# A change to a kernel

A Trainium2 kernel in Tile for eight cores. Each change is traced through the code before it is run; then its result is given, and at the end why.

## The inputs

From the reference program:

~~~python
D_MODEL = 1024
BATCH = 1
SEQ = 1024
DEPTH = 1
CHUNK = 64
Q_BLOCK = 128
HEAD_DIM = 64
FOX_HEADS = 8
SB_HEADS = 8
FOX_WIDTH = FOX_HEADS * HEAD_DIM
SB_WIDTH = SB_HEADS * HEAD_DIM
MIX_WIDTH = FOX_WIDTH + SB_WIDTH
IN_SPLITS = (FOX_WIDTH, FOX_WIDTH, FOX_WIDTH, FOX_WIDTH, FOX_HEADS,
             SB_WIDTH, SB_WIDTH, SB_WIDTH, SB_WIDTH)
IN_WIDTH = 4 * FOX_WIDTH + FOX_HEADS + 4 * SB_WIDTH
DEEPNORM_ALPHA = (2.0 * DEPTH) ** 0.25
DEEPNORM_BETA = (8.0 * DEPTH) ** -0.25
LN_EPS = 1e-5
kernel_name = "hybrid_fox_stickbreaking_deepnorm_adaln"
_drawn_inputs = setup_float32
def setup_float32(seed: int = 0) -> dict:
    key = jax.random.key(0)
    ks = jax.random.split(key, 16)
    x = jax.random.normal(ks[0], (BATCH, SEQ, D_MODEL), jnp.float32)
    c = jax.random.normal(ks[1], (BATCH, D_MODEL), jnp.float32)
    w_ada = jax.random.normal(ks[2], (DEPTH, D_MODEL, 3 * D_MODEL), jnp.float32) * (0.5 * D_MODEL ** -0.5)
    b_ada = 0.02 * jax.random.normal(ks[3], (DEPTH, 3 * D_MODEL), jnp.float32)
    col_scale = []
    for idx, w in enumerate(IN_SPLITS):
        is_value = idx in (2, 6)
        col_scale.append(jnp.full((w,), DEEPNORM_BETA if is_value else 1.0, jnp.float32))
    col_scale = jnp.concatenate(col_scale)
    w_in = jax.random.normal(ks[4], (DEPTH, D_MODEL, IN_WIDTH), jnp.float32) * (D_MODEL ** -0.5) * col_scale
    b_f = 2.0 + 0.5 * jax.random.normal(ks[5], (DEPTH, FOX_HEADS), jnp.float32)
    w_out = jax.random.normal(ks[6], (DEPTH, MIX_WIDTH, D_MODEL), jnp.float32) * (MIX_WIDTH ** -0.5) * DEEPNORM_BETA
    ln_g = 1.0 + 0.02 * jax.random.normal(ks[7], (DEPTH, D_MODEL), jnp.float32)
    ln_b = 0.02 * jax.random.normal(ks[8], (DEPTH, D_MODEL), jnp.float32)
    return {"x": x, "c": c, "w_ada": w_ada, "b_ada": b_ada, "w_in": w_in, "b_f": b_f,
            "w_out": w_out, "ln_g": ln_g, "ln_b": ln_b}
def setup_float32(seed=0):
    import zlib
    import numpy as np
    out = dict(_drawn_inputs(seed))
    spreads = {}
    factors = {'b_ada': 8.0, 'b_f': 64.0, 'ln_g': 8.19, 'ln_b': 8.56}
    for name, (base, spread) in spreads.items():
        noise = np.random.default_rng([zlib.crc32(name.encode()), seed]).standard_normal(out[name].shape)
        drawn = base * np.exp(spread * noise) if base else spread * noise
        out[name] = __import__('jax').numpy.asarray(drawn.astype(out[name].dtype))
    for name, factor in factors.items():
        out[name] = (out[name] * factor).astype(out[name].dtype)
    return out
def setup_inputs():
    return {k: jnp.asarray(v).astype(jnp.bfloat16) for k, v in setup_float32(0).items()}
~~~

## The kernel

This version passes the check below. Lines that stand in the diff are not repeated here, as marked.

~~~python
import contextlib
from concourse import mybir
import concourse.bass as bass
from concourse import dve_ops
from concourse.masks import make_identity
F32 = mybir.dt.float32
BF = mybir.dt.bfloat16
AF = mybir.ActivationFunctionType
ALU = mybir.AluOpType
ALPHA = 2.0 ** 0.25
EPS = 1e-5
NEG = -1e30
GROUPS = [list(range(8))]
PIECES = [(0, 512), (512, 768), (768, 1024)]
def input_shard_spec():
    cores = ("core_a", "core_b", "hbm")
    return {"c": (None, cores), "w_ada": (None, cores, None)}
def kernel(tc, ins, outs):
    nc = tc.nc
    ET = mybir.EngineType
    pid = nc.sync.partition_id()
    with contextlib.ExitStack() as es:
        sb = es.enter_context(tc.sbuf_pool(name="sb", bufs=1))
        pa = es.enter_context(tc.psum_pool(name="pa", bufs=2))
        pb = es.enter_context(tc.psum_pool(name="pb", bufs=3))
        pc = es.enter_context(tc.psum_pool(name="pc", bufs=1))
        es.enter_context(tc.manual_schedule(engines={ET.PE, ET.Activation, ET.DVE, ET.SP, ET.Pool}))
        _body(tc, nc, ins, outs[0], pid, sb, pa, pb, pc, es)
def _body(tc, nc, ins, out, pid, sb, pa, pb, pc, es):
    x, c, w_ada, b_ada = ins["x"], ins["c"], ins["w_ada"], ins["b_ada"]
    w_in, b_f, w_out = ins["w_in"], ins["b_f"], ins["w_out"]
    ln_g, ln_b = ins["ln_g"], ins["ln_b"]
    V, A, G, PE, SP = nc.vector, nc.scalar, nc.gpsimd, nc.tensor, nc.sync
    def T(shape, dt, name):
        return sb.tile(shape, dt, name=name)
    def PA(name, dt=F32):
        return pa.tile([128, 2, 512], dt, name=name, tag="A")
    def PB(name, dt=F32):
        return pb.tile([128, 512], dt, name=name, tag="B")
    def PC(name, dt=F32):
        return pc.tile([128, 512], dt, name=name, tag="C")
    def after(ins_, on):
        tc.add_manual_dep(ins_.ins, on.ins.name,
                          mybir.DependencyInfo(mybir.DependencyClass.Sync, mybir.DependencyReason.DATA), reason="queue order")
    def mm(out_, lhsT, rhs, start, stop=True, skip=False, **kw):
        return PE.matmul(out_, lhsT=lhsT, rhs=rhs, start=start, stop=stop, skip_group_check=skip, **kw)
    ccol = T([128, 1], BF, "ccol")
    A.dma_start(out=ccol[:], in_=c[0:1, :].rearrange("o p -> p o"))
    bada = T([24, 128], BF, "bada")
    A.dma_start(out=bada[:], in_=b_ada[0].rearrange("(t p) -> t p", p=128))
    xm = T([128, 1024], BF, "xm")
    for i in range(2):
        SP.dma_start(out=xm[:, i * 512:(i + 1) * 512], in_=x[0, bass.ds(pid * 128, 128), i * 512:(i + 1) * 512])
    wa = T([128, 3072], BF, "wa")
    SP.dma_start(out=wa[:, 0:2048], in_=w_ada[0, :, 0:2048])
    W = T([128, 8, 513], BF, "W")
    goff = {0: (0, 2056), 1: (512, 2568), 2: (1536, 3592), 3: (1024, 3080)}
    def loadw(g):
        return [SP.dma_start(
            out=W[:, :, g * 128 + s * 64: g * 128 + (s + 1) * 64],
            in_=w_in[0, :, bass.ds(pid * 64 + goff[g][s], 64)].rearrange("(t p) c -> p t c", p=128)) for s in range(2)]
    loadw(3)
    SP.dma_start(out=W[:, :, 512:513], in_=w_in[0, :, bass.ds(pid + 2048, 1)].rearrange("(t p) c -> p t c", p=128))
    loadw(0)
    pieces = []
    for i, (a0, a1) in enumerate(PIECES):
        R = (a1 - a0) // 8
        nt = 128 // R
        pieces.append(dict(i=i, a0=a0, a1=a1, w=a1 - a0, h=a0 // 512, nj=a1 // 128, R=R, nt=nt, cw=1024 // nt,
                           Y=T([128, a1 - a0], BF, f"Y{i}"), ya=T([128, 8, R], BF, f"ya{i}"),
# ... lines 71 to 78 stand in the diff
    mh = T([128, 1], F32, "mh")
# ... lines 80 to 90 stand in the diff
            mm(d_[:], wrm[:, 0:128], wrm[:], True)
    th = T([128, 1], F32, "th")
    cs = T([128, 1], BF, "cs")
    A.activation(th[:], ccol[:], AF.Tanh, scale=0.5)
    tpc = PC("tpc", BF)
    PE.transpose(tpc[:, 0:24], bada[:], idb[0:24, 0:24])
# ... lines 97 to 106 stand in the diff
    st = T([128, 2, 6], F32, "st")
    mv = T([128, 2], F32, "mv")
    for i in range(2):
        V.bn_stats(st[:, i, :], xm[:, i * 512:(i + 1) * 512])
    V.bn_aggr(mv[:], st[:].rearrange("p a b -> p (a b)"))
    ve1 = T([128, 1], F32, "ve1")
    rs1 = T([128, 1], F32, "rs1")
    V.tensor_scalar(ve1[:], mv[:, 1:2], EPS, None, op0=ALU.add)
    G.tensor_tensor(rs1[:], ve1[:], mh[:], op=ALU.pow)
    pm = PC("pm")
    for j in range(16):
# ... lines 118 to 137 stand in the diff
    SP.dma_start(out=bfc[:], in_=b_f[0:1, bass.ds(pid, 1)].to_broadcast([128, 1]))
    SP.dma_start(out=wa[:, 2048:3072], in_=w_ada[0, :, 2048:3072])
    loadw(2)
    wo = T([128, 8, 1024], BF, "wo")
    wv = w_out[0].rearrange("(s r d) c -> s d r c", s=2, d=64)
    for s in range(2):
        SP.dma_start(out=wo[s * 64:(s + 1) * 64, :, :], in_=wv[s])
    lng, lnb = {}, {}
    for p in pieces:
        i, R, nt, cw = p["i"], p["R"], p["nt"], p["cw"]
        p["xr"] = T([128, cw], BF, f"xr{i}")
        for e in range(nt):
            SP.dma_start(out=p["xr"][e * R:(e + 1) * R, :], in_=x[0, bass.ds(pid * R + p["a0"], R), e * cw:(e + 1) * cw])
        if R not in lng:
            lng[R] = T([128, cw], BF, f"lng{R}")
            lnb[R] = T([128, cw], BF, f"lnb{R}")
            for e in range(nt):
                SP.dma_start(out=lng[R][e * R:(e + 1) * R, :], in_=ln_g[0:1, e * cw:(e + 1) * cw].to_broadcast([R, cw]))
                SP.dma_start(out=lnb[R][e * R:(e + 1) * R, :], in_=ln_b[0:1, e * cw:(e + 1) * cw].to_broadcast([R, cw]))
    rcv_col()
    for r_ in rcv_u:
        r_()
    msum = T([128, 16], F32, "msum")
    V.tensor_reduce(msum[:], allcol[:].rearrange("p r j -> p j r"), axis=mybir.AxisListType.X, op=ALU.add)
    sc1 = T([128, 8], F32, "sc1")
    V.scalar_tensor_tensor(sc1[:], msum[:, 8:16], 1.0, bT[:, 8:16], op0=ALU.add, op1=ALU.add)
# ... lines 164 to 259 stand in the diff
    V.memset(nlx[:, 0:1], 0.0)
# ... lines 261 to 294 stand in the diff
    G.tensor_copy(qf[0:64, :], qa[0:64, :])
    G.tensor_copy(qs[64:128, :], qa[64:128, :])
    G.tensor_copy(kf[0:64, :], ka[0:64, :])
    G.tensor_copy(ks[64:128, :], ka[64:128, :])
    pg = PC("pg")
# ... lines 300 to 306 stand in the diff
    G.affine_select(idf[:], idf[:], pattern=[[-1, 128]], compare_op=ALU.not_equal, fill=1.0, base=0, channel_multiplier=1)
    for R, m_ in pairM.items():
# ... lines 309 to 314 stand in the diff
    def gmm(h, ts):
# ... lines 316 to 351 stand in the diff
        mlv = ML[:, 4 * h:4 * h + 4, :]
        V.tensor_copy(mlv[:, :, 96], m)
        V.tensor_tensor(r1_[:], m, mlv[:, :, 96], op=ALU.subtract)
        V.tensor_copy(mlv[:, :, 97], r1_[:])
    def mrow(h):
# ... lines 357 to 369 stand in the diff
        started = set()
        for j in js:
            lo = max(j * 128 - h * 512, 0)
            for e in range(2):
                l2 = max(lo, e * 256)
                if l2 < (e + 1) * 256:
                    mm(sp[e * 64:e * 64 + 32, l2 - e * 256:256], selS[:, j, :], L[(h, j)][:, l2 - lo:(e + 1) * 256 - lo],
                       e not in started, skip=True, tile_position=(0, e * 64))
                    started.add(e)
        for e in range(2):
            A.copy(qs[0:8, h * 512 + e * 256:h * 512 + (e + 1) * 256], sp[e * 64:e * 64 + 8, 0:256])
# ... lines 381 to 424 stand in the diff
        n = q1 - q0
        diag = q0 == j * 128
        if j == 0:
            p["ofs"] = PB(f"ofs{i}")
            p["shared"] = p["w"] <= 256
            p["rs"] = p["ofs"][:, 256:512] if p["shared"] else PB(f"rs{i}")[:, :]
        sp = PA(f"se_{i}_{j}")
        lo = q0 - max(j * 128, h * 512)
        mm(sp[:, 0, 0:n], kf[:, j * 128:(j + 1) * 128], qf[:, q0:q1], True)
        mm(sp[:, 1, 0:n], ks[:, j * 128:(j + 1) * 128], qs[:, q0:q1], True)
        if diag:
            mm(sp[:, 0, 0:128], idb[:], mF[:], False, skip=True)
            mm(sp[:, 1, 0:128], idb[:], mS[:], False, skip=True)
        mm(sp[:, 1, 0:n], ntri[:], L[(h, j)][:, lo:lo + n], False, skip=True)
        Pw = T([128, 2, n], BF, f"Pw_{i}_{j}")
        A.activation(Pw[:], sp[:, :, 0:n], AF.Exp)
        p[j] = Pw
    def pv(p, j):
        Pw = p[j]
        lo, wd = max(j * 128, p["a0"]) - p["a0"], p["w"]
        ofs, rs = p["ofs"], p["rs"]
# ... lines 446 to 453 stand in the diff
        V.reciprocal(p["rc"][:], p["rs"][:, 0:nb])
    def fin2(p):
        i, wd, h = p["i"], p["w"], p["h"]
        go = p["a0"] - h * 512
        gg = gs[h]
        rb = p["rs"]
        for b in range(wd // 128):
# ... lines 461 to 467 stand in the diff
        p["op"] = op
        mm(op[:, 0:cw], idb[:], p["xr"][:], True, skip=True)
        for r in range(8):
            for e in range(nt):
                mm(op[e * R:(e + 1) * R, 0:cw], p["ya"][:, r, :], wg[r][:, e * cw:(e + 1) * cw], False, skip=True, tile_position=(0, e * R))
        st2 = T([128, 6], F32, f"st2{i}")
        mv2 = T([128, 2], F32, f"mv2{i}")
        V.bn_stats(st2[:], op[:, 0:cw])
        V.bn_aggr(mv2[:], st2[:])
        mq = T([128, 2], F32, f"mq{i}")
        V.tensor_copy(mq[:, 0:1], mv2[:, 0:1])
        V.scalar_tensor_tensor(mq[:, 1:2], mv2[:, 0:1], mv2[:, 0:1], mv2[:, 1:2], op0=ALU.mult, op1=ALU.add)
        p["mq"] = mq
    def ln2(p):
        i, R, nt, cw, op = p["i"], p["R"], p["nt"], p["cw"], p["op"]
        pp = op[:, cw:cw + 2] if cw < 512 else PA(f"pp{i}")[:, 0, 0:2]
        mm(pp, pairM[R][:], p["mq"][:], True)
        m_ = T([128, 2], F32, f"mm{i}")
        V.tensor_copy(m_[:], pp)
        va = T([128, 1], F32, f"va{i}")
        V.scalar_tensor_tensor(va[:], m_[:, 0:1], m_[:, 0:1], m_[:, 1:2], op0=ALU.mult, op1=ALU.subtract)
        ve = T([128, 1], F32, f"ve{i}")
        V.tensor_scalar(ve[:], va[:], -1.0, EPS / (ALPHA * ALPHA), op0=ALU.mult, op1=ALU.add)
        rs2 = T([128, 1], F32, f"rs2{i}")
        G.tensor_tensor(rs2[:], ve[:], mh[:], op=ALU.pow)
        t1 = T([128, cw], F32, f"t1{i}")
# ... lines 494 to 500 stand in the diff
    def tanhs():
        for h in range(2):
            tg = T([128, 512], F32, f"tg{h}")
# ... lines 504 to 533 stand in the diff
~~~

## The check

Each version is built for the chip and then run in the instruction-level simulator with its race detector on. The run must end, and the outputs must be finite and agree with the reference within bounds. A version can fail by a data race, a semaphore race, a deadlock, NaN or inf, wrong values, a read of memory that it has not written, or a refusal by the build. The simulator fills memory that was never written with NaN and refuses most reads of bytes that still belong to an earlier tile. Tile gives a tile its slot at its first write; tiles of one tag take their slots in the order in which the code first writes them, while other ready work may be reordered; a deadlock over slots is found when the kernel is built. The race detector takes semaphore waits and drains, with what follows from them, as order. Queue order serves between TensorE's matmuls and transposes, except in the row-tile case below; on another engine it does not order a compute instruction's write after an earlier compute instruction's read, whatever the distance. It also counts as data races, when nothing orders them, two engines on one PSUM bank and 32-partition quadrant, reads included; two matmuls from different row tiles of one tiling mode into one bank and quadrant; and two Pool instructions in which different Q7 cores both read or both write the same 16 partitions, the cores being counted from each operand's start partition. A wait on an engine's compute instruction covers its earlier compute instructions. Most reads of SBUF or PSUM bytes last written under another tensor's name are refused, padding included.

## Change 1, to the kernel above

~~~diff
--- before.py
+++ after.py
@@ -71,8 +71,8 @@
                            gat=T([128, 8, 1024 // nt], BF, f"gat{i}")))
     allcol = T([128, 8, 16], F32, "allcol")
     allgate = T([128, 8, 8], F32, "allgate")
-    uT = [T([128, 8, 4, 128], BF, f"uT{h}") for h in range(2)]
-    bufs = [allcol, uT[0], uT[1], allgate] + [p["ya"] for p in pieces] + [p["gat"] for p in pieces]
+    uT = [T([128, 8, 2, 128], BF, f"uT{h}") for h in range(4)]
+    bufs = [allcol, allgate] + uT + [p["ya"] for p in pieces] + [p["gat"] for p in pieces]
     idb = T([128, 128], BF, "idb")
     G.memset(idb[:], 0.0)
     G.affine_select(idb[:], idb[:], pattern=[[-1, 128]], compare_op=ALU.not_equal, fill=1.0, base=0, channel_multiplier=1)
@@ -80,11 +80,22 @@
     G.memset(mh[:], -0.5)
     cx = es.enter_context(tc.collective(replica_groups=GROUPS, shared_outs=[b_[:] for b_ in bufs], sems=len(bufs)))
     def exchange(k, src, **pat):
-        n_ = cx.remote_dma_broadcast_einops(bufs[k][:] if k not in (1, 2) else bufs[k][:].rearrange("p r t s -> p r (t s)"),
+        n_ = cx.remote_dma_broadcast_einops(bufs[k][:] if not 2 <= k < 6 else bufs[k][:].rearrange("p r t s -> p r (t s)"),
                                             src, remote_sem=cx.sems[k], **pat)
         return lambda: cx.wait_inc(cx.sems[k], n_, acquire=[bufs[k][:]])
     wrm = T([128, 512], BF, "wrm")
     V.memset(wrm[:], 0.0)
+    qa = T([128, 1024], BF, "qa")
+    ka = T([128, 1024], BF, "ka")
+    qf = T([128, 1024], BF, "qf")
+    kf = T([128, 1024], BF, "kf")
+    qs = T([128, 1024], BF, "qs")
+    ks = T([128, 1024], BF, "ks")
+    VV = T([128, 8, 128], BF, "VV")
+    ML = T([128, 8, 128], BF, "ML")
+    NL = T([128, 8, 128], BF, "NL")
+    for t_ in (ks[0:64, :], qf[64:128, :], kf[64:128, :], qs[0:64, :]):
+        V.memset(t_, 0.0)
     def warm(n, name):
         d_ = PC(name)
         for _ in range(n):
@@ -97,10 +108,9 @@
     V.scalar_tensor_tensor(cs[:], th[:], 1.0, ccol[:], op0=ALU.add, op1=ALU.mult)
     bT = T([128, 24], F32, "bT")
     V.tensor_copy(bT[:], tpc[:, 0:24])
+    warm(7, "warm0")
     ones64 = T([128, 64], BF, "ones64")
     G.memset(ones64[:], 1.0)
-    ones1 = T([1, 128], BF, "ones1")
-    G.memset(ones1[:], 1.0)
     selS = T([128, 8, 32], BF, "selS")
     G.memset(selS[:], 1.0)
     G.affine_select(selS[:], selS[:], pattern=[[1, 8], [-1, 32]], compare_op=ALU.is_gt, fill=0.0, base=0, channel_multiplier=0)
@@ -118,20 +128,21 @@
         mm(pm[:, j:j + 1], wa[:, j * 128:(j + 1) * 128], cs[:], True)
     nmr = T([128, 1], F32, "nmr")
     xn = T([128, 1024], BF, "xn")
-    xnT = [T([128, 512], BF, f"xnT{h}") for h in range(2)]
+    xnT = [T([128, 256], BF, f"xnT{h}") for h in range(4)]
     V.scalar_tensor_tensor(nmr[:], mv[:, 0:1], -1.0, rs1[:], op0=ALU.mult, op1=ALU.mult)
     A.activation(xn[:, 512:1024], xm[:, 512:1024], AF.Identity, bias=nmr[:, 0:1], scale=rs1[:, 0:1])
-    V.tensor_scalar(xn[:, 0:512], xm[:, 0:512], mv[:, 0:1], rs1[:, 0:1], op0=ALU.subtract, op1=ALU.mult)
+    for i in range(2):
+        V.tensor_scalar(xn[:, i * 256:(i + 1) * 256], xm[:, i * 256:(i + 1) * 256], mv[:, 0:1], rs1[:, 0:1], op0=ALU.subtract, op1=ALU.mult)
     col = T([128, 24], F32, "col")
     V.tensor_scalar(col[:, 0:16], pm[:, 0:16], 0.5, None, op0=ALU.mult)
     rcv_col = exchange(0, col[:, 0:16], repeat="R p f -> S p R f")
     rcv_u = []
-    for h in range(2):
+    for h in range(4):
         tp = PB(f"tp{h}", BF)
-        for t in range(4):
-            PE.transpose(tp[:, t * 128:(t + 1) * 128], xn[:, (h * 4 + t) * 128:(h * 4 + t + 1) * 128], idb[:])
-        last_ev = V.tensor_copy(xnT[h][:], tp[:])
-        rcv_u.append(exchange(1 + h, xnT[h][:], repeat="R p f -> S p R f"))
+        for t in range(2):
+            PE.transpose(tp[:, t * 128:(t + 1) * 128], xn[:, (h * 2 + t) * 128:(h * 2 + t + 1) * 128], idb[:])
+        last_ev = V.tensor_copy(xnT[h][:], tp[:, 0:256])
+        rcv_u.append(exchange(2 + h, xnT[h][:], repeat="R p f -> S p R f"))
     for ins_ in loadw(1):
         after(ins_, last_ev)
     bfc = T([128, 1], BF, "bfc")
@@ -164,96 +175,86 @@
     shT = T([128, 8], BF, "shT")
     V.tensor_tensor(shT[:], msum[:, 0:8], bT[:, 0:8], op=ALU.add)
     Wm = T([128, 8, 513], BF, "Wm")
-    def scalew(eng, lo, hi):
-        for t in range(8):
-            eng.tensor_scalar(Wm[:, t, lo:hi], W[:, t, lo:hi], sc1[:, t:t + 1], None, op0=ALU.mult)
+    def scalew(lo, hi, ts=range(8)):
+        for t in ts:
+            V.tensor_scalar(Wm[:, t, lo:hi], W[:, t, lo:hi], sc1[:, t:t + 1], None, op0=ALU.mult)
     bias = T([128, 3], F32, "bias")
     def biasof(gk):
         bp = PC(f"bp{gk}")
         for t in range(8):
             mm(bp[:, 0:1], W[:, t, gk * 128:(gk + 1) * 128], shT[:, t:t + 1], t == 0, t == 7)
         V.tensor_copy(bias[:, gk:gk + 1], bp[:, 0:1])
-    warm(2, "warm0")
+    warm(4, "warm1")
+    for tq in range(4):
+        scalew(384, 513, range(2 * tq, 2 * tq + 2))
+        scalew(0, 128, range(2 * tq, 2 * tq + 2))
     vbp = PC("vbp")
     for t in range(8):
-        mm(vbp[0:1, 0:129], shT[:, t:t + 1], W[:, t, 384:513], t == 0, t == 7)
-    scalew(V, 384, 513)
-    scalew(G, 0, 128)
-    vb = T([1, 3, 129], BF, "vb")
-    V.tensor_copy(vb[:], vbp[0:1, 0:129].rearrange("p (o c) -> p o c", o=1).to_broadcast([1, 3, 129]))
+        mm(vbp[:, 0:129], shT[:, t:t + 1].to_broadcast([128, 128]), W[:, t, 384:513], t == 0, t == 7)
+    vb = T([128, 129], F32, "vb")
+    V.tensor_copy(vb[:], vbp[:, 0:129])
     biasof(0)
     qs8 = T([128, 1], F32, "qs8")
     V.tensor_scalar(qs8[:], bias[:, 0:1], 0.125, None, op0=ALU.mult)
-    warm(6, "warm1")
-    qa = T([128, 1024], BF, "qa")
-    ka = T([128, 1024], BF, "ka")
-    qf = T([128, 1024], BF, "qf")
-    kf = T([128, 1024], BF, "kf")
-    qs = T([128, 1024], BF, "qs")
-    ks = T([128, 1024], BF, "ks")
-    vf = T([128, 8, 64], BF, "vf")
-    vs = T([128, 8, 64], BF, "vs")
-    ML = T([128, 8, 128], BF, "ML")
-    NL = T([128, 8, 128], BF, "NL")
-    for t_ in (ks[0:64, :], ML[:], NL[:], qf[64:128, :], kf[64:128, :], qs[0:64, :]):
-        V.memset(t_, 0.0)
-    V.memset(kf[96:98, :], 1.0)
-    V.memset(qf[96:101, :], 1.0)
+    warm(3, "warm2")
     ctri = T([128, 128], F32, "ctri")
     onesf = T([128, 128], F32, "onesf")
     idf = T([128, 128], F32, "idf")
     idn = T([128, 128], BF, "idn")
-    idh = [T([128, 128], BF, f"idh{a}") for a in range(2)]
-    mh2 = [T([128, 128], BF, f"mh2{a}") for a in range(2)]
+    hA = T([128, 128], BF, "hA")
+    hB = T([128, 128], BF, "hB")
     mF = T([128, 128], BF, "mF")
     mS = T([128, 128], BF, "mS")
     ntri = T([128, 128], BF, "ntri")
+    selN = T([128, 128], BF, "selN")
     pairM = {R: T([128, 128], F32, f"pairM{R}") for R in lng}
-    for t_, v_ in [(ctri, 1.0), (onesf, 1.0), (idf, 0.0), (idn, 0.0), (idh[0], 0.0), (idh[1], 0.0), (mh2[0], 0.0), (mh2[1], 0.0),
+    V.memset(ML[:], 0.0)
+    V.memset(NL[:], 0.0)
+    V.memset(ML[:, :, 98:101], -1.0)
+    V.memset(NL[:, :, 96:98], 1.0)
+    for t_, v_ in [(ctri, 1.0), (onesf, 1.0), (idf, 0.0), (idn, 0.0), (hA, 0.0), (hB, 0.0), (selN, 1.0),
                    (mF, 0.0), (mS, 0.0), (ntri, -1.0)] + [(m_, 0.0) for m_ in pairM.values()]:
         V.memset(t_[:], v_)
     ks8 = ks[0:32, :].rearrange("p (b k) -> p b k", b=8)
     G.affine_select(ks8, ks8, pattern=[[-1, 8], [0, 128]], compare_op=ALU.not_equal, fill=-1.0, base=0, channel_multiplier=1)
     G.affine_select(ctri[:], ctri[:], pattern=[[1, 128]], compare_op=ALU.is_ge, fill=0.0, base=0, channel_multiplier=-1)
     G.affine_select(idn[:], idn[:], pattern=[[-1, 128]], compare_op=ALU.not_equal, fill=-1.0, base=0, channel_multiplier=1)
-    for a in range(2):
-        for s in range(2):
-            r = slice(s * 64, s * 64 + 64)
-            G.affine_select(idh[a][r, :], idh[a][r, :], pattern=[[-1, 128]], compare_op=ALU.not_equal, fill=1.0, base=a * 64, channel_multiplier=1)
-        G.affine_select(mh2[a][0:64, :], mh2[a][0:64, :], pattern=[[-1, 128]], compare_op=ALU.is_ge, fill=NEG, base=a * 64, channel_multiplier=1)
-        G.affine_select(mh2[a][64:128, :], mh2[a][64:128, :], pattern=[[1, 128]], compare_op=ALU.is_gt, fill=NEG, base=-a * 64, channel_multiplier=-1)
+    G.affine_select(selN[96:128, :], selN[96:128, :], pattern=[[0, 128]], compare_op=ALU.is_ge, fill=0.0, base=-2, channel_multiplier=1)
+    G.affine_select(selN[96:128, :], selN[96:128, :], pattern=[[0, 128]], compare_op=ALU.is_ge, fill=0.0, base=4, channel_multiplier=-1)
+    BIG, SM, HU = 1e25, 1e-10, 1e12
+    def put(t_, base, cm, fill, op=ALU.not_equal, step=1):
+        G.affine_select(t_, t_, pattern=[[step, 128]], compare_op=op, fill=fill, base=base, channel_multiplier=cm)
+    put(hA[0:64, :], 0, -2, BIG)
+    put(hA[0:64, :], -1, -2, 1.0)
+    put(hB[0:64, :], 1, 2, -HU, ALU.is_ge, -1)
+    put(hB[0:64, :], -1, -2, -SM)
+    put(hA[64:128, :], 0, -2, 1.0)
+    put(hA[64:128, :], -1, -2, BIG)
+    put(hB[64:128, :], -1, -2, -HU, ALU.is_ge, 1)
+    put(hB[64:128, :], -1, -2, -SM)
     vp = [PB(f"vp{b}") for b in range(3)]
-    def vmm(half):
+    def vmm(ts):
         for sti in range(8):
             b, i = divmod(sti, 3)
-            for t in range(4 * half, 4 * half + 4):
-                mm(vp[b][:, i * 129:(i + 1) * 129], uT[half][:, sti, t % 4, :], Wm[:, t, 384:513], False, skip=True)
+            for t in ts:
+                mm(vp[b][:, i * 129:(i + 1) * 129], uT[t // 2][:, sti, t % 2, :], Wm[:, t, 384:513], t == 0 and i == 0, skip=True)
     QK = [PA(f"qk{gk}") for gk in range(2)]
     def qk(gk, ts):
         for t in ts:
             for h in range(2):
-                mm(QK[gk][:, h, :], Wm[:, t, gk * 128:(gk + 1) * 128], uT[t // 4][:, 4 * h:4 * h + 4, t % 4, :], t == 0, t == 7)
-    for b in range(3):
-        n = 3 if b < 2 else 2
-        mm(vp[b][:, 0:n * 129], ones1[:], vb[:, 0:n, :].rearrange("p a b -> p (a b)"), True)
-    vmm(0)
-    qk(0, range(0, 4))
-    vmm(1)
-    qk(0, range(4, 8))
-    scalew(G, 128, 256)
+                mm(QK[gk][:, h, :], Wm[:, t, gk * 128:(gk + 1) * 128], uT[t // 2][:, 4 * h:4 * h + 4, t % 2, :], t == 0, t == 7)
+    for tq in range(4):
+        vmm(range(2 * tq, 2 * tq + 2))
+        qk(0, range(2 * tq, 2 * tq + 2))
+    scalew(128, 256)
     biasof(1)
     negb = T([128, 1], F32, "negb")
-    V.tensor_scalar(negb[:], bfc[:], -1.0, None, op0=ALU.mult)
+    V.scalar_tensor_tensor(negb[:], bfc[:], -1.0, vb[:, 128:129], op0=ALU.mult, op1=ALU.subtract)
     nlf = T([128, 8], F32, "nlf")
     for b in range(3):
         n = 3 if b < 2 else 2
         v3 = vp[b][:, 0:n * 129].rearrange("p (a b) -> p a b", b=129)
         A.activation(nlf[:, b * 3:b * 3 + n], v3[:, :, 128], AF.Softplus, bias=negb[:], scale=-1.0)
-    for b in range(3):
-        n = 3 if b < 2 else 2
-        v3 = vp[b][:, 0:n * 129].rearrange("p (a b) -> p a b", b=129)
-        V.tensor_copy(vf[:, b * 3:b * 3 + n, :], v3[:, :, 0:64])
-        A.copy(vs[:, b * 3:b * 3 + n, :], v3[:, :, 64:128])
     nlx = T([128, 8], F32, "nlx")
     zer = T([128, 8], F32, "zer")
     V.memset(zer[:], 0.0)
@@ -261,34 +262,37 @@
     V.tensor_tensor_scan(nlx[:, 1:8], nlf[:, 0:7], zer[:, 0:7], 0.0, op0=ALU.add, op1=ALU.add)
     V.tensor_scalar(qa[:, 0:512], QK[0][:, 0, :], bias[:, 0:1], 0.125, op0=ALU.add, op1=ALU.mult)
     A.activation(qa[:, 512:1024], QK[0][:, 1, :], AF.Identity, bias=qs8[:, 0:1], scale=0.125)
-    qk(1, range(0, 4))
+    qk(1, range(0, 3))
     nfp = PC("nfp")
     mm(nfp[:, 0:8], ctri[:], nlf[:], True, False)
     mm(nfp[:, 0:8], onesf[:], nlx[:], False, True)
-    nf = T([128, 8], F32, "nf")
     r1 = T([128, 8], F32, "nr1")
     r2 = T([128, 8], F32, "nr2")
-    nhl = T([128, 2, 8], BF, "nhl")
-    V.tensor_copy(nf[:], nfp[:, 0:8])
-    V.tensor_copy(nhl[:, 0, :], nf[:])
-    V.tensor_tensor(r1[:], nf[:], nhl[:, 0, :], op=ALU.subtract)
-    V.tensor_copy(nhl[:, 1, :], r1[:])
-    V.tensor_tensor(r2[:], r1[:], nhl[:, 1, :], op=ALU.subtract)
-    G.tensor_copy(NL[:, :, 98], nhl[:, 0, :])
-    G.tensor_copy(NL[:, :, 99], nhl[:, 1, :])
-    G.tensor_copy(NL[:, :, 100], r2[:])
-    qk(1, range(4, 8))
+    V.tensor_copy(NL[:, :, 98], nfp[:, 0:8])
+    V.tensor_tensor(r1[:], nfp[:, 0:8], NL[:, :, 98], op=ALU.subtract)
+    V.tensor_copy(NL[:, :, 99], r1[:])
+    V.tensor_tensor(r2[:], r1[:], NL[:, :, 99], op=ALU.subtract)
+    V.tensor_copy(NL[:, :, 100], r2[:])
+    for b in range(3):
+        n = 3 if b < 2 else 2
+        v3 = vp[b][:, 0:n * 129].rearrange("p (a b) -> p a b", b=129)
+        V.tensor_tensor(VV[:, b * 3:b * 3 + n, :], v3[:, :, 0:128],
+                        vb[:, 0:128].rearrange("p (o c) -> p o c", o=1).to_broadcast([128, n, 128]), op=ALU.add)
+    qk(1, range(3, 6))
+    for h in range(2):
+        np_ = PB(f"nr{h}")
+        for b in range(4):
+            mm(np_[:, b * 128:(b + 1) * 128], NL[:, 4 * h + b, :], idb[:], True)
+        A.copy(kf[96:101, h * 512:(h + 1) * 512], np_[96:101, :])
+    qk(1, range(6, 8))
+    V.tensor_scalar(ka[:, 0:512], QK[1][:, 0, :], bias[:, 1:2], None, op0=ALU.add)
+    A.activation(ka[:, 512:1024], QK[1][:, 1, :], AF.Identity, bias=bias[:, 1:2])
     nfb = T([128, 1024], F32, "nfb")
     for h in range(2):
         nbp = PB(f"nbp{h}")
-        for b in range(4):
-            bl = h * 4 + b
-            for z in range(2):
-                mm(nbp[:, b * 128:(b + 1) * 128], nhl[:, z, bl:bl + 1].to_broadcast([128, 128]), idb[:], z == 0, z == 1)
+        mm(nbp[:], selN[96:128, :], kf[96:128, h * 512:(h + 1) * 512], True)
         A.copy(nfb[:, h * 512:(h + 1) * 512], nbp[:])
-    V.tensor_scalar(ka[:, 0:512], QK[1][:, 0, :], bias[:, 1:2], None, op0=ALU.add)
-    A.activation(ka[:, 512:1024], QK[1][:, 1, :], AF.Identity, bias=bias[:, 1:2])
-    scalew(G, 256, 384)
+    scalew(256, 384)
     biasof(2)
     gb2 = T([128, 1], F32, "gb2")
     V.tensor_scalar(gb2[:], bias[:, 2:3], 0.5, None, op0=ALU.mult)
@@ -300,7 +304,7 @@
     for j in range(8):
         mm(pg[:, j:j + 1], wa[:, (16 + j) * 128:(17 + j) * 128], cs[:], True)
     V.tensor_scalar(col[:, 16:24], pg[:, 0:8], 0.5, None, op0=ALU.mult)
-    exchange(3, col[:, 16:24], repeat="R p f -> S p R f")()
+    exchange(1, col[:, 16:24], repeat="R p f -> S p R f")()
     G.affine_select(mF[:], mF[:], pattern=[[1, 128]], compare_op=ALU.is_ge, fill=NEG, base=0, channel_multiplier=-1)
     G.affine_select(mS[:], mS[:], pattern=[[1, 128]], compare_op=ALU.is_gt, fill=NEG, base=0, channel_multiplier=-1)
     G.affine_select(ntri[:], ntri[:], pattern=[[-1, 128]], compare_op=ALU.is_ge, fill=0.0, base=0, channel_multiplier=1)
@@ -309,6 +313,24 @@
         nt = 128 // R
         for k in range(-(nt - 1), nt):
             G.affine_select(m_[:], m_[:], pattern=[[-1, 128]], compare_op=ALU.not_equal, fill=1.0 / nt, base=k * R, channel_multiplier=1)
+    gsum = T([128, 8], F32, "gsum")
+    gT = T([128, 8], BF, "gT")
+    gall = T([128, 1024], BF, "gall")
+    wg = [T([128, 1024], BF, f"wg{r}") for r in range(8)]
+    def gateall():
+        V.tensor_reduce(gsum[:], allgate[:].rearrange("p r j -> p j r"), axis=mybir.AxisListType.X, op=ALU.add)
+        V.tensor_tensor(gsum[:], gsum[:], bT[:, 16:24], op=ALU.add)
+        V.tensor_scalar(gT[:], gsum[:], 0.5 / ALPHA, None, op0=ALU.mult)
+        for h in range(2):
+            gtp = PC(f"gtp{h}")
+            for r in range(4):
+                mm(gtp[:, r * 128:(r + 1) * 128], gT[:, 4 * h + r:4 * h + r + 1].to_broadcast([128, 128]), idb[:], True)
+            A.copy(gall[:, h * 512:(h + 1) * 512], gtp[:])
+        for r in range(5):
+            G.tensor_tensor(wg[r][:], wo[:, r, :], gall[:], op=ALU.mult)
+    def wgv():
+        for r in range(5, 8):
+            V.tensor_tensor(wg[r][:], wo[:, r, :], gall[:], op=ALU.mult)
     gb = [T([128, 512], F32, f"gb{h}") for h in range(2)]
     gs = [T([128, 512], F32, f"gs{h}") for h in range(2)]
     gp = {}
@@ -316,36 +338,34 @@
         if ts[0] == 0:
             gp[h] = PC(f"gp{h}")
         for t in ts:
-            mm(gp[h][:], Wm[:, t, 256:384], uT[t // 4][:, 4 * h:4 * h + 4, t % 4, :], t == 0, t == 7)
+            mm(gp[h][:], Wm[:, t, 256:384], uT[t // 2][:, 4 * h:4 * h + 4, t % 2, :], t == 0, t == 7)
         if ts[-1] == 7:
             A.activation(gb[h][:], gp[h][:], AF.Identity, bias=bias[:, 2:3])
     L = {}
     mcol = T([128, 8, 2], F32, "mcol")
     junk = [T([128, 512], BF, f"junk{i}") for i in range(2)]
-    zhold = []
-    def first(i, kc, h, j):
-        n1 = min(512, (i + 1) * 128 - kc * 512)
-        q0, q1 = max(j * 128, h * 512), (h + 1) * 512
-        n2 = q1 - q0
-        sp = PB(f"s1_{i}_{kc}")
-        if len(zhold) == 0:
-            zhold.extend([PA(f"z1_{h}_{j}")] * 2)
-        zp = zhold.pop()[:, len(zhold), :]
-        sdiag = kc * 512 + n1 == (i + 1) * 128
-        zdiag = q0 == j * 128
-        mm(sp[:, 0:n1], qa[0:64, i * 128:(i + 1) * 128], ka[0:64, kc * 512:kc * 512 + n1], True)
-        mm(zp[:, 0:n2], ka[64:128, j * 128:(j + 1) * 128], qa[64:128, q0:q1], True)
-        for a in range(2):
-            if sdiag:
-                mm(sp[:, n1 - 128:n1], idh[a][0:64, :], mh2[a][0:64, :], False, skip=True)
-            if zdiag:
-                mm(zp[:, 0:128], idh[a][64:128, :], mh2[a][64:128, :], False, skip=True)
-        Lt = T([128, n2], BF, f"L_{h}_{j}")
-        L[(h, j)] = Lt
-        A.activation(Lt[:], zp[:, 0:n2], AF.Softplus)
-        s0 = -3.0e38 if kc == 0 else mcol[:, i, 0:1]
-        V.custom_op(dve_ops.TENSOR_TENSOR_REDUCE_ADD_MAX, out=junk[kc][:, 0:n1], in0=sp[:, 0:n1], in1=nfb[:, kc * 512:kc * 512 + n1],
-                    s0=s0, s1=1.0, accum_out=mcol[:, i, kc:kc + 1])
+    def first(*two):
+        zt = PA(f"z1_{two[0][2]}_{two[0][3]}")
+        act = []
+        for n_, (i, kc, h, j) in enumerate(two):
+            n1 = min(512, (i + 1) * 128 - kc * 512)
+            q0, q1 = max(j * 128, h * 512), (h + 1) * 512
+            n2 = q1 - q0
+            sp = PB(f"s1_{i}_{kc}")
+            zp = zt[:, n_, :]
+            mm(sp[:, 0:n1], qa[0:64, i * 128:(i + 1) * 128], ka[0:64, kc * 512:kc * 512 + n1], True)
+            mm(zp[:, 0:n2], ka[64:128, j * 128:(j + 1) * 128], qa[64:128, q0:q1], True)
+            if kc * 512 + n1 == (i + 1) * 128:
+                mm(sp[:, n1 - 128:n1], hA[0:64, :], hB[0:64, :], False, skip=True)
+            if q0 == j * 128:
+                mm(zp[:, 0:128], hA[64:128, :], hB[64:128, :], False, skip=True)
+            s0 = -3.0e38 if kc == 0 else mcol[:, i, 0:1]
+            V.custom_op(dve_ops.TENSOR_TENSOR_REDUCE_ADD_MAX, out=junk[kc][:, 0:n1], in0=sp[:, 0:n1], in1=nfb[:, kc * 512:kc * 512 + n1],
+                        s0=s0, s1=1.0, accum_out=mcol[:, i, kc:kc + 1])
+            act.append((h, j, n2, zp))
+        for h, j, n2, zp in act:
+            L[(h, j)] = T([128, n2], BF, f"L_{h}_{j}")
+            A.activation(L[(h, j)][:], zp[:, 0:n2], AF.Softplus)
     def msplit(h):
         m = mcol[:, 4 * h:4 * h + 4, h]
         r1_ = T([128, 4], F32, f"r1_{h}")
@@ -357,13 +377,7 @@
         mp = PC(f"mp{h}")
         for b in range(4):
             mm(mp[:, b * 128:(b + 1) * 128], ML[:, 4 * h + b, :], idn[:], True)
-        A.copy(qf[96:98, h * 512:(h + 1) * 512], mp[96:98, :])
-    def nrow(h):
-        np_ = PC(f"nr{h}")
-        for b in range(4):
-            mm(np_[:, b * 128:(b + 1) * 128], NL[:, 4 * h + b, :], idb[:], True)
-        A.copy(kf[96:101, h * 512:(h + 1) * 512], np_[96:101, :])
-        G.memset(kf[96:98, h * 512:(h + 1) * 512], 1.0)
+        A.copy(qf[96:101, h * 512:(h + 1) * 512], mp[96:101, :])
     def suffix(h):
         sp = PC(f"suf{h}")
         js = list(range(0 if h == 0 else 1, 4 * h + 4))
@@ -381,44 +395,19 @@
     p0 = [(0, 0, 0, 3), (1, 0, 0, 2), (2, 0, 0, 1), (3, 0, 0, 0)]
     p1 = [(4, 0, 1, 0), (4, 1, 1, 7), (5, 0, 1, 1), (5, 1, 1, 6), (6, 0, 1, 2), (6, 1, 1, 5), (7, 0, 1, 3), (7, 1, 1, 4)]
     gmm(0, range(0, 8))
-    for p in p0[:2]:
-        first(*p)
-    nrow(0)
-    for p in p0[2:]:
-        first(*p)
+    first(p0[0], p0[1])
+    gateall()
+    first(p0[2], p0[3])
     msplit(0)
     gmm(1, range(0, 4))
-    for p in p1[:2]:
-        first(*p)
+    first(p1[0], p1[1])
     gmm(1, range(4, 8))
-    for p in p1[2:4]:
-        first(*p)
+    first(p1[2], p1[3])
     suffix(0)
-    for p in p1[4:6]:
-        first(*p)
+    first(p1[4], p1[5])
     mrow(0)
-    for p in p1[6:]:
-        first(*p)
-    nrow(1)
+    first(p1[6], p1[7])
     msplit(1)
-    gsum = T([128, 8], F32, "gsum")
-    gT = T([128, 8], BF, "gT")
-    gall = T([128, 1024], BF, "gall")
-    wg = [T([128, 1024], BF, f"wg{r}") for r in range(8)]
-    V.tensor_reduce(gsum[:], allgate[:].rearrange("p r j -> p j r"), axis=mybir.AxisListType.X, op=ALU.add)
-    V.tensor_tensor(gsum[:], gsum[:], bT[:, 16:24], op=ALU.add)
-    V.tensor_scalar(gT[:], gsum[:], 0.5 / ALPHA, None, op0=ALU.mult)
-    def gateall():
-        for h in range(2):
-            gtp = PB(f"gtp{h}")
-            for r in range(4):
-                mm(gtp[:, r * 128:(r + 1) * 128], gT[:, 4 * h + r:4 * h + r + 1].to_broadcast([128, 128]), idb[:], True)
-            V.tensor_copy(gall[:, h * 512:(h + 1) * 512], gtp[:])
-        for r in range(4):
-            G.tensor_tensor(wg[r][:], wo[:, r, :], gall[:], op=ALU.mult)
-    def wgv():
-        for r in range(4, 8):
-            V.tensor_tensor(wg[r][:], wo[:, r, :], gall[:], op=ALU.mult)
     def scores(p, j):
         i, h = p["i"], p["h"]
         q0, q1 = max(j * 128, p["a0"]), p["a1"]
@@ -446,8 +435,8 @@
         for b in range(lo // 128, wd // 128):
             mm(rs[:, b:b + 1], Pw[:, 0, b * 128 - lo:(b + 1) * 128 - lo], ones64[:, 0:1], j == 0 and b == 0, skip=True)
         st_ = j == 0 and not p["shared"]
-        mm(ofs[0:64, lo:wd], vf[:, j, :], Pw[:, 0, :], st_, skip=True)
-        mm(ofs[64:128, lo:wd], vs[:, j, :], Pw[:, 1, :], st_, skip=True)
+        mm(ofs[0:64, lo:wd], VV[:, j, 0:64], Pw[:, 0, :], st_, skip=True)
+        mm(ofs[64:128, lo:wd], VV[:, j, 64:128], Pw[:, 1, :], st_, skip=True)
     def fin1(p):
         i, nb = p["i"], p["w"] // 128
         p["rc"] = T([128, nb], F32, f"rc{i}")
@@ -461,7 +450,7 @@
             mm(rb[0:64, b * 128:(b + 1) * 128], p["rc"][:, b:b + 1].to_broadcast([128, 64]), idf[:], True)
         V.tensor_tensor(gg[0:64, go:go + wd], rb[0:64, 0:wd], gg[0:64, go:go + wd], op=ALU.mult)
         V.tensor_tensor(p["Y"][:], p["ofs"][:, 0:wd], gg[:, go:go + wd], op=ALU.mult)
-        exchange(4 + i, p["Y"][:].rearrange("p (s f) -> p s f", s=8), rearrange="R P S F -> S P R F")()
+        exchange(6 + i, p["Y"][:].rearrange("p (s f) -> p s f", s=8), rearrange="R P S F -> S P R F")()
     def outproj(p):
         i, R, nt, cw = p["i"], p["R"], p["nt"], p["cw"]
         op = PC(f"op{i}")
@@ -494,7 +483,7 @@
         V.scalar_tensor_tensor(t1[:], op[:, 0:cw], m_[:, 0:1], lng[R][:], op0=ALU.subtract, op1=ALU.mult)
         res = T([128, cw], BF, f"res{i}")
         V.scalar_tensor_tensor(res[:], t1[:], rs2[:, 0:1], lnb[R][:], op0=ALU.mult, op1=ALU.add)
-        exchange(4 + len(pieces) + i, res[:], repeat="R P F -> S P R F")()
+        exchange(6 + len(pieces) + i, res[:], repeat="R P F -> S P R F")()
         ov = out[0, p["a0"]:p["a1"], :].rearrange("(r w) (e c) -> e w r c", r=8, e=nt)
         for e in range(nt):
             SP.dma_start(out=ov[e], in_=p["gat"][e * R:(e + 1) * R, :, :])
@@ -504,30 +493,30 @@
             A.activation(tg[:], gb[h][:], AF.Tanh, scale=0.5)
             V.scalar_tensor_tensor(gs[h][:], tg[:], 1.0, gb[h][:], op0=ALU.add, op1=ALU.mult)
     units = [(p, j) for p in pieces for j in range(p["nj"])]
-    LAG = 2
     todo = {}
     def at(idx, f, *a_):
         todo.setdefault(idx, []).append((f, a_))
-    at(1, gateall)
     at(1, suffix, 1)
     at(1, mrow, 1)
-    at(2, tanhs)
-    at(3, wgv)
+    at(1, tanhs)
+    at(2, wgv)
     idx = 0
-    while idx < len(units) + LAG or any(k >= idx for k in todo):
+    while idx < len(units) + 2 or any(k >= idx for k in todo):
         if idx < len(units):
             scores(*units[idx])
-        if LAG <= idx < len(units) + LAG:
-            p, j = units[idx - LAG]
-            pv(p, j)
-            if j == p["nj"] - 1:
-                fin1(p)
-                last = p is pieces[-1]
-                at(idx + 1, fin2, p)
-                if last:
-                    at(idx + 2, warm, 8, "warm2")
-                at(idx + (3 if last else 7), outproj, p)
-                at(idx + (4 if last else 9), ln2, p)
+        if idx % 2 == 1:
+            for u in (idx - 3, idx - 2):
+                if 0 <= u < len(units):
+                    p, j = units[u]
+                    pv(p, j)
+                    if j == p["nj"] - 1:
+                        fin1(p)
+                        last = p is pieces[-1]
+                        at(idx if last else idx + 1, fin2, p)
+                        if last:
+                            at(idx + 1, warm, 8, "warm3")
+                        at(idx + (2 if last else 7), outproj, p)
+                        at(idx + (3 if last else 9), ln2, p)
         for f, a_ in todo.pop(idx, []):
             f(*a_)
         idx += 1
~~~

### Trace

1. The hunks, in order.
 - `uT` goes from two [128,8,4,128] tiles to four [128,8,2,128]; `bufs` is reordered and grows from 10 to 12 entries.
 - `exchange` tests `2 <= k < 6`; the q/k tiles, `VV`, `ML`, `NL` and four memsets move up.
 - `warm0` moves and `ones1` goes.
 - `xnT` becomes four [128,256] tiles with four `tp` tiles (tag B).
 - `scalew` runs on VectorE only; `vb` becomes [128,129] F32; `hA`/`hB` replace `idh`/`mh2`, and `selN` is new.
 - `vp` loses its bias matmul; `VV` replaces `vf`/`vs`; `nr` moves to tag B; `nfb` comes from `kf`.
 - `gateall` moves up onto tag C; `first` takes pairs; `mrow` copies five rows.
 - `pv` and the closing work are rescheduled.

2. Indices of `bufs`: allcol 0, allgate 1, uT 2..5, ya 6..8, gat 9..11. The calls are `exchange(0`, `exchange(1`, `2 + h` for h=0..3, `6 + i` and `6 + len(pieces) + i` = 9..11. Each has one semaphore of the `sems=len(bufs)` = 12. The uT view is [128,8,256] and its source [128,256]. Every index agrees.

3. Transposes: h=0 takes xn chunks 0,1; h=3 takes 6,7. `tp3` reuses the slot of `tp0` after its VectorE copy, which precedes it in code. Readers use `uT[t // 2][..., t % 2, :]`: t=5 gives uT[2], index 1, which is chunk 5. Only `tp[:, 0:256]` is written and read.

4. Does `vp` start properly without the bias matmul? At bank 0, sti=0, t=0 has start=True, clearing bits on the whole bank over 128 partitions. sti=1, t=0 has i=1, no start, so its columns 129..257 have clear bits and overwrite. sti=3 and sti=6 start banks 1 and 2. Later tq only add, since t is never 0 again. The PSUM page of the Trainium skill allows this idiom with disjoint columns.

5. The bias: `vbp` uses `shT[:, t:t + 1].to_broadcast([128, 128])`, so every partition holds the row. `negb` = -bfc - vb[128], and Softplus(-x + negb) gives softplus(-(x+vb+bf)). `VV` adds vb to columns 0..127, split in `pv` into 0:64 and 64:128. ScalarE and VectorE both read `vp`: the VectorE adds come after the scan over nlf, and Tile orders same-bank pairs. One PSUM input per add, so it is legal.

6. `NL`: memset 0, then columns 96:98 = 1, and 98, 99, 100 from nfp, r1, r2. `np_[m, n]` = NL[n, m], so rows 96..100 go to `kf[96:101]`. `kf[64:128, :]` was zeroed early, so rows 101..127 are defined when `nbp` reads `kf[96:128]`. `selN`: channel-2>=0 and 4-channel>=0 keep channels 2..4, rows 98..100. The product sums three parts of nf on all partitions. Both operands start at 96, K=32, a position the TensorE page lists; each nbp bank receives this one matmul alone, so no second row tile meets it.

7. `qf` rows: `ML[:, :, 98:101]` = -1 times idn gives +1; columns 96, 97 from `msplit` give -m. With kf rows 1, 1, nf parts the score is qk - m + nf. The removed `V.memset(qf[96:101, :], 1.0)` is therefore replaced by the copy `qf[96:101]` from `mp[96:101]`, before scores of that half: mrow(0) precedes the loop, and mrow(1) at idx 1 precedes unit 4.

8. Masks: is the single-matmul triangle exact? hA[p,2p]=1e25, hA[p,2p+1]=1. hB[p,k]=-1e12 for k>2p+1, -1e-10 at k=2p+1. Row q=0: k=0 gives 0, k=1 gives -1e15, k=2 gives -1e37. Row q=1: k=1 gives -1e-10, k=2 gives -1e12. Row 127 (p=63): k=127 gives -1e-10. Masked exactly for k>q. The lower half: key 2p has -1e12 for q<=2p and -1e-10 at 2p+1; key 2p+1 has -1e37 for q<=2p, -1e15 at 2p+1, 0 beyond. Strict as required. -1e37 is below the fp32 limit in size, and bf16 has the exponent. Softplus there is 0. The Pool pieces cover partitions 0:64 and 64:128 without overlap; repeated calls on one slice use the same cores.

9. `first`: both masks use the row tile of their scores (0 for sp, 64 for zp), and sp, zp are separate banks. Two tag-B tiles per call against three slots; the prior calls' custom ops precede on VectorE. The four p0 entries share `junk[0]`, and the p1 pairs also use `mcol[:,i,0:1]`, on VectorE with Tile's waits.

10. Tag B, three slots: vp0..2, then nr0 after VV b=0, nr1 after b=1, nbp0 after b=2, nbp1 after the nr0 copy. TensorE waits there only on VectorE and ScalarE work earlier in the code. Tag C, one slot: bp1, nfp, bp2, pg, gp0, gtp0, gtp1, gp1, suf0, mp0. gp1 spans two `gmm` calls with only `first` (tags A, B) between. No cycle over slots appears.

11. Loop: 4+6+8 = 18 units. idx 3 does pv of 0,1; idx 5 of 2,3; idx 11 of 8,9; idx 19 of 16,17, and 19 < 20 runs. fin1 falls at 5, 11, 19; fin2 at 6, 12, 19, the last appended before `todo.pop(19)`. ofs0 and rs0 free at 6 ahead of ofs1 at 7; ofs1 frees at 12 ahead of ofs2 at 13. outproj at 12, 18, 21 and ln2 at 14, 20, 22. At 20 the list holds ln2 of piece 1 (queued at 11) before warm3 (queued at 19), so slot C is free for it.

12. `gateall`: allgate is acquired in `exchange(1...)()` earlier in code; `wg` 0..4 on Pool and 5..7 on VectorE at idx 2 cover all eight before outproj at 12. SBUF: `vf`/`vs` 2 KiB become VV 2 KiB, the masks shrink and nhl goes, so no growth matters.

13. No fault was found on the printed lines. The riskiest new access is the 32-row matmul reading `kf[96:128]`, closed by `V.memset` over `kf[64:128, :]` and the copy into `kf[96:101]`. What remains uncertain is an unprinted builder rule on the tile at row 96. The forecast is a pass.

Verdict before the run: it passes the check (chance of passing: 80 in 100).

### Result

The version passed the check.

## Why change 1 passed

A near version deadlocked:

~~~text
concourse.bass_interp.DeadlockException: Deadlock detected!
Tile suf0_771 (needed by I-772, InstMatmult from kernel.py::46) is waiting for a slot of tag 'C' of pool 'pc' (bufs=1); all of that tag's slots are held by gp1_734.
If the tiles on a line above must be live at the same time, raise bufs= for their tag or give some of them another tag.
Core 0, ins I-773, InstMatmult from kernel.py::46 deadlocked waiting for instruction I-772, InstMatmult from kernel.py::46 to start in instruction I-773
Core 0, ins I-774, InstMatmult from kernel.py::46 deadlocked waiting for instruction I-773, InstMatmult from kernel.py::46 to start in instruction I-774
~~~

From that version to this one:

~~~diff
--- before.py
+++ after.py
@@ -400,10 +400,9 @@
     first(p0[2], p0[3])
     msplit(0)
-    gmm(1, range(0, 3))
+    gmm(1, range(0, 4))
     first(p1[0], p1[1])
-    gmm(1, range(3, 6))
+    gmm(1, range(4, 8))
     first(p1[2], p1[3])
     suffix(0)
-    gmm(1, range(6, 8))
     first(p1[4], p1[5])
     mrow(0)
~~~

The tag `C` pool is `bufs=1`, so every `PC(...)` tile must be finished, its last reader included, before the next tile of that tag is first written. The place most easily broken is `gp[1]`, which two `gmm` calls fill around `first(p1[0], p1[1])`.

In the passing version `gmm(1, range(0, 4))` and `gmm(1, range(4, 8))` both stand before `suffix(0)`. The second has `ts[-1] == 7`, so its last matmul and the `A.activation(gb[h][:], gp[h][:], ...)` that reads the tile come before `suf0` is first written. Between the two calls the only PSUM tiles that `first` writes are `PA` and `PB` tiles. The slot is then free for `suf0`, and after it for `mp0`.

The near version cut the sum into three and left `gmm(1, range(6, 8))` after `suffix(0)`. `manual_schedule` lists `ET.PE`, so TensorE takes its matmuls here in the order written, and `suf0`'s first matmul stands ahead of the ones that finish `gp1`. It waits for the slot, and the slot waits for matmuls queued behind it. The message names both: `suf0_771` waits for tag `'C'`, held by `gp1_734`.

The rule comes from the check's slot rule and the message. Such a cycle is found at build, so no program reaches a chip.

The trace in hindsight. The forecast was right. Step 10 decided it: it listed the tag `C` tiles in order, saw that "gp1 spans two `gmm` calls" and that only tags A and B are written between them. That is the very place the near version broke.

The mask values of step 8 stand on recount: in row q=0, k=1 gives 1e25 times -1e-10, which is -1e15, and k=2 gives 1e25 times -1e12, which is -1e37. 

Step 13's doubt about the 32-row matmul at row 96 rested on a guess about the builder; the pass settles that the build accepts it and that the outputs with it stay within bounds, nothing about the chip.

To carry over. When an accumulation into a tile from a one-slot tag is split and interleaved with other work, check that its last matmul and its reader are written before the next tile of that tag is first written.
